# A change to a kernel

A Trainium2 kernel in Tile. Each change is traced through the code before it is run; then its result is given, and at the end why.

## The inputs

From the reference program:

~~~python
D_MODEL = 1024
BATCH = 1
SEQ = 512
DEPTH = 2
N_A_LAYERS = DEPTH // 2
N_B_LAYERS = DEPTH - N_A_LAYERS
CHUNK = 128
A_WIDTH = D_MODEL
A_GROUPS = 8
A_GROUP_DIM = A_WIDTH // A_GROUPS
HEAD_DIM = 64
N_Q_HEADS = D_MODEL // HEAD_DIM
N_KV_HEADS = 4
GQA_GROUP = N_Q_HEADS // N_KV_HEADS
WINDOW = 128
BLOCK = 128
D_FF = 2816
CONV_WIDTH = 3
PLE_DIM = 256
EPS = 1e-6
kernel_name = "yoco_gmlp_swa_sink_hybrid"
_drawn_inputs = setup_inputs
def setup_inputs(seed: int = 0) -> dict:
    key = jax.random.key(seed)
    ks = jax.random.split(key, 26)
    f32 = jnp.float32
    def nrm(k, shape, scale):
        return jax.random.normal(k, shape, f32) * scale
    def gain(k, shape):
        return 1.0 + 0.02 * jax.random.normal(k, shape, f32)
    d = D_MODEL
    return {
        "x": nrm(ks[0], (BATCH, SEQ, d), 1.0),
        "p": nrm(ks[1], (DEPTH, BATCH, SEQ, PLE_DIM), 1.0),
        "norm_mix": gain(ks[2], (DEPTH, d)),
        "norm_ffn": gain(ks[3], (DEPTH, d)),
        "norm_ple": gain(ks[4], (DEPTH, d)),
        "norm_kv": gain(ks[5], (d,)),
        "norm_final": gain(ks[6], (d,)),
        "a_w_in": nrm(ks[7], (N_A_LAYERS, d, 2 * A_WIDTH), d ** -0.5),
        "a_norm_v": gain(ks[8], (N_A_LAYERS, A_WIDTH)),
        "a_w_s": nrm(ks[9], (N_A_LAYERS, A_GROUPS, CHUNK, CHUNK), CHUNK ** -0.5),
        "a_b_s": 1.0 + nrm(ks[10], (N_A_LAYERS, A_GROUPS, CHUNK), 0.02),
        "a_w_out": nrm(ks[11], (N_A_LAYERS, A_WIDTH, d), A_WIDTH ** -0.5),
        "w_kv": nrm(ks[12], (d, 2 * N_KV_HEADS * HEAD_DIM), d ** -0.5),
        "b_w_q": nrm(ks[13], (N_B_LAYERS, d, N_Q_HEADS * HEAD_DIM), d ** -0.5),
        "b_sinks": nrm(ks[14], (N_B_LAYERS, N_Q_HEADS), 0.5),
        "b_w_o": nrm(ks[15], (N_B_LAYERS, N_Q_HEADS * HEAD_DIM, d), (N_Q_HEADS * HEAD_DIM) ** -0.5),
        "f_w_up": nrm(ks[16], (DEPTH, d, 2 * D_FF), d ** -0.5),
        "f_conv_w": nrm(ks[17], (DEPTH, CONV_WIDTH, 2 * D_FF), CONV_WIDTH ** -0.5),
        "f_conv_b": nrm(ks[18], (DEPTH, 2 * D_FF), 0.01),
        "f_w_down": nrm(ks[19], (DEPTH, D_FF, d), D_FF ** -0.5),
        "ple_w_in": nrm(ks[20], (DEPTH, PLE_DIM, d), PLE_DIM ** -0.5),
        "ple_w_gate": nrm(ks[21], (DEPTH, d, d), d ** -0.5),
        "ple_b_gate": nrm(ks[22], (DEPTH, d), 0.01),
    }
def setup_inputs(seed=0):
    import zlib
    import numpy as np
    out = dict(_drawn_inputs(seed))
    spreads = {}
    factors = {'norm_mix': 3.428,
     'norm_ffn': 3.746,
     'norm_ple': 64.0,
     'norm_kv': 8.0,
     'norm_final': 7.486,
     'a_norm_v': 7.98,
     'a_b_s': 5.419,
     'b_sinks': 22.768,
     'f_conv_b': 7.294,
     'ple_b_gate': 64.0}
    for name, (base, spread) in spreads.items():
        noise = np.random.default_rng([zlib.crc32(name.encode()), seed]).standard_normal(out[name].shape)
        drawn = base * np.exp(spread * noise) if base else spread * noise
        out[name] = __import__('jax').numpy.asarray(drawn.astype(out[name].dtype))
    for name, factor in factors.items():
        out[name] = (out[name] * factor).astype(out[name].dtype)
    return out
~~~

## The kernel

This version passes the check below. Parts that the changes do not touch are left out, as marked.

~~~python
from contextlib import ExitStack
import concourse.bass as bass
import concourse.tile as tile
from concourse import mybir
from concourse._compat import with_exitstack
from concourse.masks import make_identity
F32 = mybir.dt.float32
F32R = mybir.dt.float32r
AF = mybir.ActivationFunctionType
ALU = mybir.AluOpType
P = 128
D = 1024
S = 512
KD = D // P
NC = S // P
FF = 2816
NJ = FF // P
PARTS = [(0, 8), (8, 15), (15, 22)]
SLOTS = 9
N = S // 2
HEADS = 16
HD = 64
GROUPS = 4
GQ = HEADS // GROUPS
EPS = 1e-6
FAR = 1e37
VEC = {}
# ... lines 28 to 35 left out
NVEC = _at
UNIT = 1024
WBUFS = 4
FIRST = [(0, 0, 1), (1, 0, 1), (0, 1, 2), (1, 1, 2), (0, 2, 4), (0, 4, 8), (1, 2, 4), (1, 4, 8)]
IDLE = 9
@with_exitstack
def tile_yoco(ctx: ExitStack, tc: tile.TileContext, t, out: bass.AP, out_b: bass.AP):
    nc = tc.nc
    const = ctx.enter_context(tc.tile_pool(name="const", bufs=1))
    hp = ctx.enter_context(tc.tile_pool(name="hp", bufs=1))
    xp = ctx.enter_context(tc.tile_pool(name="xp", bufs=1))
    ap = ctx.enter_context(tc.tile_pool(name="arena", bufs=1))
    wp = ctx.enter_context(tc.tile_pool(name="wp", bufs=1))
    mp = ctx.enter_context(tc.tile_pool(name="mp", bufs=1))
    tp = ctx.enter_context(tc.tile_pool(name="tp", bufs=2))
    mmp = ctx.enter_context(tc.tile_pool(name="mmp", bufs=8, space=bass.MemoryType.PSUM))
    def psum(name):
        return mmp.tile([P, S], F32, tag="mm", name=name)
    pieces, paired = [], set()
    def plan(ap_, n, cols, own=None):
        if own and len(own) > 1:
            m = n // len(own)
            cuts = [(q * m, m) for q in range(len(own))]
        else:
            m = n if n <= UNIT else (n // cols + 1) // 2 * cols
            cuts = [(0, m), (m, n - m)] if m < n else [(0, n)]
        pieces.append((ap_, n, cuts, own))
    def plan_cols(w, n_chunks, kk, cols=256, k0=0):
        for c in range(n_chunks):
            plan(w[c, :, k0 * cols : (k0 + kk) * cols], kk * cols, cols)
    def plan_pair(w, k0, k1, own=None):
        paired.add(len(pieces))
        plan(w[:, :, k0 * 256 : k1 * 256].rearrange("c p m -> p c m"), (k1 - k0) * S, S, own)
    def plan_ffn(l):
        for i, (j0, j1) in enumerate(PARTS):
            if i == 0:
                plan_cols(t["w_up"][l], j1, KD)
            else:
                plan_cols(t["w_up"][l, j0 + 1 : j1], j1 - j0 - 1, KD)
            if i + 1 < len(PARTS):
                plan_cols(t["w_up"][l, j1 : j1 + 1], 1, KD)
            else:
                plan(t["pT"][l], 2 * S, S, own=[(mp, "m4", "m5")])
                plan_cols(t["w_pin"][l], 2, 4)
            plan_cols(t["w_down"][l], 4, j1 - j0, k0=j0)
    for q, k0, k1 in FIRST:
        plan_pair(t["w_v"][2 * q : 2 * q + 2], k0, k1)
    plan_cols(t["w_u"], 4, KD)
    plan_cols(t["w_out"], 4, KD)
    plan_ffn(0)
    plan_cols(t["w_gate"][0], 4, KD)
    plan_cols(t["w_kv"][0:1], 1, KD)
    plan_cols(t["w_q"][0:1], 1, KD)
    plan_cols(t["w_kv"][1:2], 1, KD)
    plan_cols(t["w_q"][1:4], 3, KD)
    plan_cols(t["w_o"], 4, KD)
    plan_ffn(1)
    free = [j % SLOTS for j in range(NJ, NJ + 8)]
    for c in range(2):
        for k0 in (0, 4):
            plan_pair(t["w_gate"][1, 2 * c : 2 * c + 2], k0, k0 + 4,
                      [(ap, f"ah{q}", f"al{q}") for q in free[k0 : k0 + 4]] if c else None)
    units = [(i, q, lo, n) for i, p in enumerate(pieces) for q, (lo, n) in enumerate(p[2])]
    raws, ready = {}, {}
    state = {"raw": 0, "unit": 0, "next": 0, "tags": [0, 1, 2], "turn": 0, "pt": 0}
    def load(upto, queue=nc.sync):
        while state["raw"] < min(upto, len(pieces)):
            j = state["raw"]
            a, m = pieces[j][:2]
            tags = state["tags"]
            r = wp.tile([P, 2 * UNIT], F32, tag=f"r{tags[state['turn'] % len(tags)]}", bufs=1, name=f"wraw{j}")
            state["turn"] += 1
            queue.dma_start(r[:, :m].rearrange("p (c m) -> p c m", c=2) if j in paired else r[:, :m], a)
            raws[j] = r
            state["raw"] += 1
    def pump(upto):
        while state["unit"] < min(upto, len(units)):
            i, q, lo, n = units[state["unit"]]
            load(i + 1)
            u = state["unit"]
            own = pieces[i][3]
            if own:
                pool, *tags = own[q]
                wh, wl = (pool.tile([P, n], F32R, tag=tg, name=f"own{u}_{tg}") for tg in tags)
            else:
                wh = wp.tile([P, UNIT], F32R, tag="wh", bufs=WBUFS, name=f"wh{u}")
                wl = wp.tile([P, UNIT], F32R, tag="wl", bufs=WBUFS, name=f"wl{u}")
            if i in paired:
                whole = raws[i][:, : pieces[i][1]].rearrange("p (c k n) -> p k c n", c=2, n=256)
                src = whole[:, lo // S : (lo + n) // S]
                hi, low = (x[:, :n].rearrange("p (k c n) -> p k c n", c=2, n=256) for x in (wh, wl))
            else:
                src, hi, low = raws[i][:, lo : lo + n], wh[:, :n], wl[:, :n]
            if u == 0:
                nc.vector.tensor_copy(hi, src)
            else:
                nc.scalar.copy(hi, src)
            nc.vector.tensor_sub(low, src, hi.bitcast(F32))
            ready[u] = (wh, wl, n)
            state["unit"] += 1
    def take():
        u = state["next"]
        pump(u + 1)
        state["next"] += 1
        return ready.pop(u)
    def chunk(cols, kk, ahead=WBUFS):
        pump(state["next"] + ahead)
        parts = []
        while len(parts) < kk:
            wh, wl, n = take()
            parts += [(wh, wl, j * cols) for j in range(n // cols)]
        assert len(parts) == kk
        return parts
    def mm3(ps, parts, xs, c0, n=P, first=True, last=True):
        for k, ((wh, wl, off), (xh, xl)) in enumerate(zip(parts, xs)):
            a, b = off + c0, off + c0 + n
            st = first and k == 0
            en = last and k == len(parts) - 1
            nc.tensor.matmul(ps, wh[:, a:b], xh, start=st, stop=False)
            nc.tensor.matmul(ps, wh[:, a:b], xl, start=False, stop=False)
            nc.tensor.matmul(ps, wl[:, a:b], xh, start=False, stop=en)
    def mm3t(ps, xs, parts, c0, n, tok, first=True, last=True):
        for k, ((wh, wl, off), (xh, xl)) in enumerate(zip(parts, xs)):
            a, b = off + c0, off + c0 + n
            s = slice(tok * P, (tok + 1) * P)
            st = first and k == 0
            en = last and k == len(parts) - 1
            nc.tensor.matmul(ps, xh[:, s], wh[:, a:b], start=st, stop=False)
            nc.tensor.matmul(ps, xl[:, s], wh[:, a:b], start=False, stop=False)
            nc.tensor.matmul(ps, xh[:, s], wl[:, a:b], start=False, stop=en)
    vec = const.tile([P, NVEC], F32, name="vec")
    def v(name, i):
        c = VEC[name] + i
        return vec[:, c : c + 1]
    h = [hp.tile([P, S], F32, tag=f"h{k}", name=f"h{k}") for k in range(KD)]
    nc.sync.dma_start(vec[:, :KD], t["vec"][:, :KD])
    load(1, nc.scalar)
    for c in range(2):
        nc.sync.dma_start(h[0][:, c * N : (c + 1) * N], t["xT"][0][:, c * N : (c + 1) * N])
    load(2)
    nc.sync.dma_start(h[1], t["xT"][1])
    load(3)
    nc.sync.dma_start(h[2], t["xT"][2])
    nc.sync.dma_start(h[3], t["xT"][3])
    load(4)
    for k in range(4, KD):
        nc.sync.dma_start(h[k], t["xT"][k])
        if k == 5:
            load(5)
    nc.sync.dma_start(vec[:, KD:], t["vec"][:, KD:])
    idle = tp.tile([P, P], F32R, tag="sq", name="idle")
    nc.vector.memset(idle.bitcast(F32), 1.0)
    one = const.tile([P, 1], F32, name="one")
    nc.vector.memset(one, 1.0)
    ones = const.tile([P, P], F32R, name="ones")
    nc.vector.tensor_copy(ones, one.to_broadcast([P, P]))
    nc.scalar.activation(const.tile([P, 1], F32, name="warm"), one, AF.Copy, scale=one)
    ps = psum("idle").rearrange("p (a b) -> p a b", a=4)
# ... lines 194 to 196 left out
    mean = const.tile([P, 1], F32, name="mean")
    nc.vector.memset(mean, 1.0 / D)
    minus_half = const.tile([P, NC], F32, name="minus_half")
    nc.vector.memset(minus_half, -0.5)
    ident = const.tile([P, P], F32, name="ident")
    make_identity(nc, ident)
    alike = const.tile([P, 4, 32], F32, name="alike")
    for q in range(4):
        s = slice(32 * q, 32 * (q + 1))
        nc.vector.tensor_scalar_mul(alike[s], ident[s, s].rearrange("p (o t) -> p o t", o=1).to_broadcast([32, 4, 32]),
                                    1.0 / D)
    def split_scaled(src, g, hi, lo):
        nc.scalar.activation(hi, src, AF.Copy, scale=g)
        nc.vector.scalar_tensor_tensor(lo, src, g, hi.bitcast(F32), op0=ALU.mult, op1=ALU.subtract)
    def split(src, hi, lo):
        nc.scalar.copy(hi, src)
        nc.vector.tensor_sub(lo, src, hi.bitcast(F32))
    def xtiles(pool, pre, tags):
        res = []
        for k in range(KD):
            hi = pool.tile([P, S], F32R, tag=f"{tags}h{k}", name=f"{pre}h{k}")
            lo = pool.tile([P, S], F32R, tag=f"{tags}l{k}", name=f"{pre}l{k}")
            res.append((hi, lo))
        return res
    class Norm:
        def __init__(self, name, gains):
            self.name = name
            self.xs = [(xtiles(pool, f"{name}{i}", tags), g) for i, (pool, tags, g) in enumerate(gains)]
            self.acc = self.quarter = None
        def split(self, k, i):
            xs, g = self.xs[i]
            split_scaled(h[k], g(k), *xs[k])
        def square(self, k, eng=None):
            sq = tp.tile([P, S], F32, tag="sq", name=f"{self.name}sq{k}")
            nc.scalar.activation(sq, h[k], AF.Square)
            if self.acc is None:
                self.acc = sq
            else:
                acc = tp.tile([P, S], F32, tag="acc", name=f"{self.name}acc{k}")
                (eng or nc.gpsimd).tensor_add(acc, self.acc, sq)
                self.acc = acc
        def take(self, k):
            self.split(k, 0)
            self.square(k, nc.vector if k == KD - 1 else None)
        def turn(self):
            sq = tp.tile([P, S], F32, tag="sq", name=f"{self.name}turn")
            nc.vector.transpose(sq, self.acc)
            self.quarter = const.tile([P, S // 32], F32, tag="quarter", bufs=1, name=f"{self.name}quarter")
            nc.vector.tensor_reduce(self.quarter, sq.rearrange("p (b f) -> p b f", f=32),
                                    axis=mybir.AxisListType.X, op=ALU.add)
        def begin(self):
            if self.quarter is None:
                self.turn()
            ps = psum(f"{self.name}ms")[:, : S // 32]
            nc.tensor.matmul(ps, alike.rearrange("p a b -> p (a b)"), self.quarter, start=True, stop=True)
            ms = ps.rearrange("p (c r) -> p r c", r=4)
            self.rt = inv_root([(slice(32 * r, 32 * (r + 1)), ms[32 * r : 32 * (r + 1), r, :]) for r in range(4)],
                               self.name, n=NC)
            return self.rt
        def rstd(self):
            r = tp.tile([P, S], F32, tag="rstd", name=f"{self.name}rstd")
            nc.scalar.copy(r, spread(self.rt, NC, self.name))
            return r
    def inv_root(ms, name, scale=1.0, n=None):
        if n is None:
            n = ms.shape[1]
            ms = [(slice(None), ms)]
        m = const.tile([P, n], F32, tag=f"ms{n}", bufs=2, name=f"{name}m")
        for some, x in ms:
            nc.vector.tensor_scalar(m[some, :], x, scale, EPS, op0=ALU.mult, op1=ALU.add)
        r = const.tile([P, n], F32, tag=f"rt{n}", bufs=2, name=f"{name}rt")
        nc.gpsimd.tensor_tensor(r, m, minus_half[:, :n], op=ALU.pow)
        return r
    def spread(r, n, name):
        dh = tp.tile([P, n, P], F32R, tag="acc", name=f"{name}dh")
        dl = tp.tile([P, n, P], F32R, tag="acc", name=f"{name}dl")
        ps = psum(f"{name}sp")[:, : n * P]
        rh = const.tile([P, n], F32R, tag=f"rh{n}", bufs=1, name=f"{name}rh")
        nc.vector.tensor_copy(rh, r)
        rl = const.tile([P, n], F32, tag=f"rl{n}", bufs=1, name=f"{name}rl")
# ... lines 277 to 280 left out
        for d, st, en in ((dh, True, False), (dl, False, True)):
            nc.tensor.matmul(ps, ones, d.rearrange("p a b -> p (a b)"), start=st, stop=en)
        return ps
    def slope(hd):
        return 2.0 ** (-8.0 * (hd + 1) / HEADS)
    def gain(name, l=0):
        return lambda k: v(name, l * KD + k)
    def dense_add(xs, kk, norm):
        for c in range(4):
            parts = chunk(256, kk)
            for j in range(2):
                m = 2 * c + j
                ps = psum(f"d{m}")
                mm3(ps, parts, xs, j * P)
                nc.vector.tensor_add(h[m], h[m], ps)
                if norm is not None:
                    norm.take(m)
    def ffn(l, norm, nxt):
        xs = norm.xs[0][0]
        rstds = []
        def up(j):
# ... lines 302 to 309 left out
            for s, ps in enumerate(pss):
                hs = tp.tile([P, S], F32, tag="hs", name=f"hs{j}_{s}")
# ... lines 312 to 314 left out
                c = tp.tile([P, S], F32, tag=f"c{s}", name=f"c{j}_{s}")
# ... lines 316 to 319 left out
            a = tp.tile([P, S], F32, tag="sg", name=f"a{j}")
            nc.scalar.activation(a, cs[0], AF.Silu)
            nc.vector.tensor_mul(a, a, cs[1])
            hi = ap.tile([P, S], F32R, tag=f"ah{j % SLOTS}", name=f"ah{j}")
            lo = ap.tile([P, S], F32R, tag=f"al{j % SLOTS}", name=f"al{j}")
            split(a, hi, lo)
            return hi, lo
        act = [up(0)]
        pe = None
        for i, (j0, j1) in enumerate(PARTS):
            act += [up(j) for j in range(j0 + 1, j1)]
            last = j1 == NJ
            if last:
                pe = ple_in_both() if l else ple_in(l)
            nact = [] if last else [up(j1)]
            dense_add(act, j1 - j0, nxt if last else None)
            act = nact
        return pe
    def ple_in(l):
        pw = chunk(S, 2)
        px = [(a[:, o : o + S], b[:, o : o + S]) for a, b, o in pw]
        pe = []
        for c in range(2):
            parts = chunk(256, 4)
            for q in range(2):
                pq = mp.tile([P, 2, S], F32, tag=f"m{2 * c + q}", name=f"pe{c}_{q}")
                for j in range(2):
                    ps = psum(f"pin{c}_{q}_{j}")
                    mm3(ps, parts[2 * q : 2 * q + 2], px, j * P)
                    nc.scalar.copy(pq[:, j, :], ps)
                    pe.append(pq[:, j, :])
        return pe
    def ple_in_both():
# ... lines 353 to 356 left out
        for c in range(2):
            parts = chunk(256, 4)
            pf = mp.tile([P, 4, N], F32, tag=f"m{c}", name=f"pef{c}")
# ... lines 360 to 365 left out
            for i in range(2):
                if c == 0:
                    tok.append(mp.tile([P, D], F32, tag=f"m{2 + i}", name=f"pet{i}"))
# ... lines 369 to 376 left out
    def ple(l, norm, nxt, pe):
        xs = norm.xs[0][0]
        rstd, held = None, []
        for c in range(4):
            parts = chunk(256, KD)
            for j in range(2):
# ... lines 383 to 387 left out
                if c or j:
                    for m, ps in held:
                        z = tp.tile([P, S], F32, tag="hs", name=f"z{m}")
                        nc.vector.tensor_mul(z, ps, rstd)
                        sg = tp.tile([P, S], F32, tag="sg", name=f"gs{m}")
# ... lines 393 to 399 left out
    zv = [mp.tile([P, D], F32, tag=f"m{c}", name=f"zv{c}") for c in range(NC)]
    vps = [[psum(f"v{q}_{c}") for c in range(NC)] for q in range(2)]
    def rows_in(k):
        if k:
            n0.split(k, 0)
        else:
            for c in range(2):
                s = slice(c * N, (c + 1) * N)
                split_scaled(h[0][:, s], v("norm_mix", 0), *(x[:, s] for x in xs[0]))
# ... lines 409 to 433 left out
    near = const.tile([P, P], F32, name="near")
    nc.gpsimd.iota(near, pattern=[[1, P]], base=0, channel_multiplier=-1, allow_small_or_imprecise_dtypes=True)
    back = const.tile([P, P], F32, name="back")
    nc.gpsimd.memset(back, -1.0 * P)
    nc.gpsimd.affine_select(out=back, in_=back, pattern=[[1, P]], compare_op=ALU.is_ge,
                            fill=0.0, base=-1, channel_multiplier=-1)
    far = const.tile([P, P], F32, name="far")
    nc.gpsimd.tensor_add(far, near, back)
    nc.gpsimd.affine_select(out=near, in_=near, pattern=[[-1, P]], compare_op=ALU.is_ge,
                            fill=-FAR, base=0, channel_multiplier=1)
    own = const.tile([P, P], F32, name="own")
    nc.gpsimd.memset(own, 1.0)
    nc.gpsimd.affine_select(out=own, in_=own, pattern=[[-1, P]], compare_op=ALU.is_ge,
                            fill=0.0, base=0, channel_multiplier=1)
    qscale = const.tile([P, KD], F32, name="qscale")
    for hd in range(HEADS):
        nc.gpsimd.memset(qscale[hd % 2 * HD : (hd % 2 + 1) * HD, hd // 2 : hd // 2 + 1], 1.0 / (8.0 * slope(hd)))
    wsT = mp.tile([P, 8, P], F32, tag="m4", name="wsT")
    nc.sync.dma_start(wsT, t["wsT"])
    bS = mp.tile([P, 8, P], F32, tag="m5", name="bS")
    nc.sync.dma_start(bS.rearrange("p a b -> p (a b)"), t["b_s"].partition_broadcast(P))
    sink = const.tile([P, HEADS], F32, name="sink")
    nc.sync.dma_start(sink, t["sinks"].partition_broadcast(P))
    nsink = const.tile([P, HEADS], F32, name="nsink")
    nc.gpsimd.tensor_scalar_mul(nsink, sink, -1.0)
    nc.gpsimd.affine_select(out=wsT, in_=wsT, pattern=[[0, 8], [1, P]], compare_op=ALU.is_ge,
                            fill=0.0, base=0, channel_multiplier=-1)
    ssv = const.tile([P, NC, 2], F32, name="ssv")
    for q in range(2):
        for c in range(NC):
            z = zv[c][:, q * S : (q + 1) * S]
            nc.scalar.activation(z, vps[q][c], AF.Gelu_apprx_tanh, scale=rt[:, c : c + 1])
            sq = tp.tile([P, S], F32, tag="sq", name=f"vsq{q}_{c}")
# ... lines 467 to 469 left out
    sv = const.tile([P, NC], F32, name="sv")
    nc.vector.tensor_reduce(sv, ssv, axis=mybir.AxisListType.X, op=ALU.add)
    rv = inv_root(sv, "v", 1.0 / D)
    for c in range(NC):
        nc.vector.tensor_scalar_mul(zv[c], zv[c], rv[:, c : c + 1])
    us = []
    for c in range(4):
# ... lines 477 to 480 left out
        for j in range(2):
            m = 2 * c + j
            ps = ups[j]
            z = tp.tile([P, S], F32, tag="hs", name=f"uz{m}")
            nc.vector.tensor_mul(z, ps, rstd)
            u = tp.tile([P, S], F32, tag="sg", name=f"u{m}")
# ... lines 487 to 491 left out
            s = tp.tile([P, S], F32, tag="c0", name=f"s{m}")
# ... lines 493 to 496 left out
            hi = ap.tile([P, S], F32R, tag=f"ah{m}", name=f"ush{m}")
            lo = ap.tile([P, S], F32R, tag=f"al{m}", name=f"usl{m}")
            split(u, hi, lo)
            us.append((hi, lo))
    nf = Norm("nf0", [(xp, "x", gain("norm_ffn", 0))])
    dense_add(us, KD, nf)
    dram = ctx.enter_context(tc.tile_pool(name="dram", bufs=1, space=bass.MemoryType.DRAM))
    lines = dram.tile([KD, 2, P], F32, name="lines")
    turned = const.tile([KD, 2, P], F32, name="turned")
    ps = psum("turned")
# ... lines 507 to 509 left out
    nc.vector.tensor_copy(turned, ps[:KD, : 2 * P].rearrange("m (i p) -> m i p", i=2))
    nc.sync.dma_start(lines, turned)
    npl = Norm("np0", [(xp, "x", gain("norm_ple", 0))])
    pe = ffn(0, nf, npl)
# ... lines 514 to 516 left out
    at = ctx.enter_context(tc.tile_pool(name="at", bufs=1))
    kh = [mp.tile([P, 2, S], F32R, tag=f"m{j}", name=f"kh{j}") for j in range(2)]
    kl = [mp.tile([P, 2, S], F32R, tag=f"m{2 + j}", name=f"kl{j}") for j in range(2)]
    sides = [slice(0, HD), slice(HD, P)]
    parts = chunk(256, KD)
    kps = [psum(f"k{j}") for j in range(2)]
    for k0, k1 in ((0, 6), (6, KD)):
        for j in range(2):
            mm3(kps[j], parts[k0:k1], xkv[k0:k1], j * P, first=k0 == 0, last=k1 == KD)
    for k in range(KD):
        nm.split(k, 1)
        if k == 3:
            nm.turn()
    rt = nm.begin()
    state["tags"] = [0, 1]
    parts = chunk(256, KD)
    qps = [psum(f"q0_{j}") for j in range(2)]
# ... lines 534 to 536 left out
    for j in range(2):
        kf = tp.tile([P, S], F32, tag="acc", name=f"kf{j}")
        nc.vector.tensor_mul(kf, kps[j], rstd)
        for e in range(2):
            nc.scalar.copy(kh[j][sides[e], e, :], kf[sides[e], :])
            nc.sync.dma_start(kh[j][sides[1 - e], e, :].bitcast(F32), kh[j][sides[e], e, :].bitcast(F32))
        for e in range(2):
            nc.vector.tensor_sub(kl[j][sides[e], e, :], kf[sides[e], :], kh[j][sides[e], e, :].bitcast(F32))
            nc.sync.dma_start(kl[j][sides[1 - e], e, :].bitcast(F32), kl[j][sides[e], e, :].bitcast(F32))
    def queries(ps, g, j):
        qf = tp.tile([P, S], F32, tag="sq", name=f"qf{g}_{j}")
        m = 2 * g + j
        nc.vector.scalar_tensor_tensor(qf, ps, qscale[:, m : m + 1], rstd, op0=ALU.mult, op1=ALU.mult)
        res = [tp.tile([P, S], F32R, tag=("hs", "sg", "c0", "c1")[2 * j + e], name=f"q{g}_{j}_{e}")
               for e in range(2)]
        if g == 0:
            for e, q in enumerate(res):
                me, it = sides[e], sides[1 - e]
                nc.scalar.copy(q[me, :], qf[me, :])
                nc.vector.tensor_sub(q[it, :], qf[me, :], q[me, :].bitcast(F32))
            return res
        hi = tp.tile([P, S], F32, tag="acc", name=f"qhi{g}_{j}")
        nc.scalar.copy(hi.bitcast(F32R), qf)
        nc.vector.tensor_sub(qf.bitcast(F32R), qf, hi)
        for e, q in enumerate(res):
            me, it = sides[e], sides[1 - e]
            nc.sync.dma_start(q[me, :].bitcast(F32), hi[me, :])
            nc.sync.dma_start(q[it, :].bitcast(F32), qf[me, :])
        return res
    qs = {0: []}
    for j in range(2):
        qs[0] += queries(qps[j], 0, j)
    vt = wp.tile([P, NC, GROUPS, 2, HD], F32R, tag="r2", bufs=1, name="vt")
    nrt = const.tile([P, NC], F32, name="nrt")
    nc.vector.tensor_scalar_mul(nrt, rt, -1.0)
    prs = mp.tile([P, 2, GQ, P + 1], F32, tag="m4", name="prs")
    diffs, vdt = [], {}
    def differences():
        for g in range(GROUPS):
            pool, tag = (ap, f"ah{5 + g}") if g < GROUPS - 1 else (mp, "m5")
            diffs.append(pool.tile([P, NC - 1, 2, HD], F32R, tag=tag, name=f"diff{g}"))
        for g in range(GROUPS):
            for c in range(1, NC):
                dh, dl = (diffs[g][:, c - 1, x, :] for x in range(2))
                src = vdt[c][:, g * HD : (g + 1) * HD]
                nc.gpsimd.tensor_copy(dh, src)
                nc.gpsimd.tensor_sub(dl, src, dh.bitcast(F32))
    box = {}
    def values(c):
        if c == 0:
            box["v"] = chunk(256, KD)
        ps = psum(f"vv{c}")
# ... lines 589 to 594 left out
        if c:
            d = vdt[c] = tp.tile([P, 2 * P], F32, tag="rstd" if c == 3 else "acc", name=f"vd{c}")
# ... lines 597 to 600 left out
    def project(g, j, k0, k1):
        if j == 0 and k0 == 0:
            box["q"] = chunk(256, KD, ahead=2)
            qs[g] = []
        if k0 == 0:
            box["qp"] = psum(f"q{g}_{j}")
        mm3(box["qp"], box["q"][k0:k1], xq[k0:k1], j * P, first=k0 == 0, last=k1 == KD)
        if k1 == KD:
            qs[g] += queries(box["qp"], g, j)
    def merge(m, k0, k1):
        if m // 2 not in box:
            box[m // 2] = chunk(256, KD, ahead=2)
        if k0 == 0:
            box[f"o{m}"] = psum(f"o{m}")
        mm3(box[f"o{m}"], box[m // 2][k0:k1], o2[k0:k1], m % 2 * P, first=k0 == 0, last=k1 == KD)
        box[f"k{m}"] = k1
    def more():
        pump(state["unit"] + 1)
    beside = {
        -1: [(values, 0), (values, 1), (values, 2), (values, 3), (differences,)],
        0: [(project, 1, 0, 0, 8), (more,)],
        1: [(project, 1, 1, 0, 8), (more,)],
        2: [(project, 2, 0, 0, 4)],
        3: [(project, 2, 0, 4, 8), (more,)],
        4: [(project, 2, 1, 0, 4), (more,)],
        5: [(project, 2, 1, 4, 8)],
        6: [(project, 3, 0, 0, 4), (more,)],
        7: [(project, 3, 0, 4, 8), (more,)],
        8: [(project, 3, 1, 0, 4)],
        9: [(project, 3, 1, 4, 8)],
        10: [(merge, 0, 0, 3), (more,)],
        11: [(merge, 0, 3, 4), (merge, 1, 0, 2), (more,)],
        12: [(merge, 1, 2, 4), (merge, 2, 0, 1)],
        13: [(merge, 2, 1, 4)],
        14: [(merge, 0, 4, 6), (merge, 1, 4, 6)],
        15: [(merge, 2, 4, 6)],
        16: [(merge, 3, 0, 6)],
        17: [(merge, 4, 0, 6)],
    }
    def fill(i):
        for f, *args in beside.get(i, []):
            f(*args)
    o2 = [[ap.tile([P, S], F32R, tag=f"a{x}{m}", name=f"o{x}{m}") for x in "hl"] for m in range(KD)]
    steps = [(g, n) for g in range(GROUPS) for n in range(NC)]
    live = {}
    def both(x):
        return x.rearrange("p (o k) -> p o k", o=1).to_broadcast([P, 2, P])
    def scores(i):
        g, n = steps[i]
        nk = 2 * P if n else P
        t0 = (n - 1) * P if n else 0
        pr = prs[:, i % 2]
        nc.gpsimd.tensor_copy(pr[:, :, P], nsink[:, GQ * g : GQ * (g + 1)])
        neg = at.tile([P, GQ], F32, tag="neg", bufs=2, name=f"neg{i}")
        for b in range(2):
            sc = psum(f"sc{i}_{b}").rearrange("p (e h k) -> p e h k", e=2, h=2)
            for j in range(2):
                o = sc[:, j].rearrange("p h k -> p (h k)")[:, :nk]
                q = qs[g][2 * b + j][:, n * P : (n + 1) * P]
                nc.tensor.matmul(o, q, kh[g // 2][:, g % 2, t0 : t0 + nk], start=True, stop=False)
                nc.tensor.matmul(o, q, kl[g // 2][:, g % 2, t0 : t0 + nk], start=False, stop=True)
            if n:
                nc.vector.copy_predicated(sc[:, :, 0, :], both(own.bitcast(mybir.dt.int32)), sc[:, :, 1, :])
            for j in range(2):
                e = 2 * b + j
                hd = GQ * g + e
                nc.vector.tensor_tensor_reduce(out=pr[:, e, :P], in0=far if n else near, in1=sc[:, j, 0, :],
                                               scale=-slope(hd), scalar=nsink[:, hd : hd + 1],
                                               op0=ALU.add, op1=ALU.min, accum_out=neg[:, e : e + 1])
        sm = at.tile([P, GQ], F32, tag="sm", bufs=2, name=f"sm{i}")
        for e in range(GQ):
            nc.scalar.activation(pr[:, e, :], pr[:, e, :], AF.Exp, bias=neg[:, e : e + 1], scale=-1.0,
                                 accum_out=sm[:, e : e + 1])
        live[i] = (pr, sm)
    def weights(i):
        pr, sm = live[i]
        ds = at.tile([P, GQ], F32, tag="ds", bufs=2, name=f"ds{i}")
        nc.vector.reciprocal(ds, sm)
        a = pr[:, :, :P]
        nc.vector.tensor_mul(a, a, ds.rearrange("p (e o) -> p e o", o=1).to_broadcast([P, GQ, P]))
        live[i] = pr
    def pair(name):
        q = state["pt"] = (state["pt"] + 1) % 3
        if q == 2:
            return [ap.tile([P, S], F32R, tag=f"a{x}{SLOTS - 1}", name=f"{name}{x}") for x in "hl"]
        return [pts4[:, 2 * q, :], pts4[:, 2 * q + 1, :]]
    def turn(i):
        g, n = steps[i]
        pr = live[i]
        tr = psum(f"tr{i}")
        for e in range(GQ):
            nc.tensor.transpose(tr[:, e * P : (e + 1) * P], pr[:, e, :P], ident)
        ph, pl = pair(f"p{i}")
        split(tr, ph, pl)
        live[i] = [(ph, pl)]
        if n:
            uh, ul = pair(f"u{i}")
            w = "p (e t) -> p e t"
            for u, p_ in ((uh, ph), (ul, pl)):
                nc.gpsimd.affine_select(out=u.rearrange(w, e=GQ), in_=p_.rearrange(w, e=GQ).bitcast(F32),
                                        pattern=[[0, GQ], [-1, P]], compare_op=ALU.is_ge, fill=0.0, base=-1,
                                        channel_multiplier=1)
            live[i].append((uh, ul))
    def mix(i):
        g, n = steps[i]
        pts = live.pop(i)
        ps = psum(f"pv{i}")
        todo = []
        for b, halves in enumerate(pts):
            both_halves = (diffs[g][:, n - 1] if b else vt[:, n, g]).rearrange("p a d -> p (a d)")
            todo += [(both_halves, x) for x in halves]
        for j, (lhs, rhs) in enumerate(todo):
            nc.tensor.matmul(ps, lhs, rhs, start=j == 0, stop=j == len(todo) - 1)
        o = side[:, 2 * S + i % 2 * N : 2 * S + (i % 2 + 1) * N].rearrange("p (b t) -> p b t", b=2)
        two = [side[sides[0], x * S : (x + 1) * S] for x in range(2)]
        for x in range(2):
            nc.scalar.copy(two[x], ps[sides[x], :])
        a, low = (x.rearrange("p (b e t) -> p e b t", b=2, e=2) for x in two)
        for e in range(2):
            nc.gpsimd.tensor_add(o[sides[e]], a[:, e], low[:, e])
        cols = slice(n * P, (n + 1) * P)
        for b in range(2):
            oh, ol = o2[2 * g + b]
            nc.scalar.copy(oh[:, cols], o[:, b, :])
            (nc.vector if i == last - 1 else nc.gpsimd).tensor_sub(ol[:, cols], o[:, b, :], oh[:, cols].bitcast(F32))
    last = len(steps)
    side = at.tile([P, 4 * S], F32, tag="vtl", name="side")
    fill(-1)
    state["tags"] = [0]
    pts4 = wp.tile([P, 4, S], F32R, tag="r1", bufs=1, name="pts4")
    for i in range(last + 2):
        if i < last:
            with tc.high_priority():
                scores(i)
        if i <= last:
            fill(i)
        if i >= 2:
            mix(i - 2)
        if i > last:
            fill(i)
        if 0 <= i - 1 < last:
            with tc.high_priority():
                turn(i - 1)
        if i < last:
            with tc.high_priority():
                weights(i)
    state["tags"] = [0, 1, 2]
    nf = Norm("nf1", [(xp, "x", gain("norm_ffn", 1))])
    for c in range(4):
        for m in (2 * c, 2 * c + 1):
            merge(m, box.get(f"k{m}", 0), KD)
            nc.vector.tensor_add(h[m], h[m], box[f"o{m}"])
            nf.take(m)
    npl = Norm("np1", [(xp, "x", gain("norm_ple", 1))])
    pef, pet = ffn(1, nf, npl)
    xs = npl.xs[0][0]
    half = slice(0, N)
    first = [(a[:, half], b[:, half]) for a, b in xs]
    facc = {}
    def gated(m, ps):
        z = tp.tile([P, N], F32, tag="hs", name=f"z{m}")
        nc.vector.tensor_mul(z, ps, rstd[:, half])
        sg = tp.tile([P, N], F32, tag="sg", name=f"gs{m}")
# ... lines 764 to 767 left out
        sq = tp.tile([P, N], F32, tag="sq", name=f"fsq{m}")
# ... lines 769 to 771 left out
        else:
            a = tp.tile([P, N], F32, tag="c0", name=f"facc{m}")
            nc.gpsimd.tensor_add(a, facc[0], sq)
            facc[0] = a
    parts = chunk(S, KD)
    pss = [psum(f"gate{m}")[:, :N] for m in range(4)]
    for m in range(4):
        mm3(pss[m], parts[:6], first[:6], m * P, last=False)
    rt = npl.begin()
    for m in range(4):
        mm3(pss[m], parts[6:], first[6:], m * P, first=False)
    turned_h = at.tile([P, 4 * S], F32, tag="vtl", name="hT")
    hT = [[turned_h[:, (2 * i + q) * S : (2 * i + q + 1) * S] for q in range(2)] for i in range(2)]
    for i in range(2):
# ... lines 786 to 789 left out
        for q in range(2):
            ps = psum(f"ht{i}_{q}")
            for m in range(4):
                nc.tensor.transpose(ps[:, m * P : (m + 1) * P], h[4 * q + m][:, N + i * P : N + (i + 1) * P], ident)
            nc.scalar.copy(hT[i][q], ps)
    parts2 = chunk(S, KD, ahead=2 * WBUFS)
    for m in range(4):
        ps = psum(f"gate{4 + m}")[:, :N]
        mm3(ps, parts2, first, m * P)
        gated(4 + m, ps)
    y = wp.tile([P, KD, N], F32, tag="r0", bufs=1, name="y")
    for m in range(KD):
        nc.scalar.activation(y[:, m, :], h[m][:, half], AF.Copy, scale=v("norm_final", m))
    brow, grow = (mp.tile([P, D], F32, tag=tag, name=f"row_{tag}") for tag in ("m4", "m5"))
    for i, r in enumerate((brow, grow)):
        nc.sync.dma_start(r.rearrange("p (m q) -> p m q", m=KD), lines[:, i, :].partition_broadcast(P))
    rows, whole = (tp.tile([P, S], F32R, tag="c1", name=f"rows{i}") for i in range(2))
    whole_f = whole.bitcast(F32)
    nc.gpsimd.memset(rows.bitcast(F32), 0.0)
    nc.vector.reciprocal(whole_f[:, 3 * P :], rstd[:, 3 * P :])
    for n, a, at0, lows in ((P, whole_f[:, 3 * P :], 0, 64), (2 * P, brow[:, D - 2 * P :], P, 32)):
        cols = slice(at0, at0 + n)
        nc.scalar.copy(whole[:, cols], a)
        for q in (0, 32, 64):
            if q == lows:
                nc.vector.tensor_sub(rows[q : q + 1, cols], a[q : q + 1], whole_f[q : q + 1, cols])
            else:
                nc.scalar.copy(rows[q : q + 1, cols], a[q : q + 1])
    ssq = const.tile([P, 2, 4], F32, name="ssq")
    total = const.tile([P, 4], F32, name="total")
    rfin = const.tile([P, 2], F32, name="rfin")
    yt = [wp.tile([P, D], F32, tag=f"r{1 + i}", bufs=1, name=f"yt{i}") for i in range(2)]
    cuts = [[(0, 512), (512, 512)], [(0, 512), (512, 256), (768, 256)]]
    def gate_t(i, n):
        c0, w = cuts[i][n]
        ps = psum(f"gt{i}_{n}")[:, :w]
        end = i == 1 and n == len(cuts[i]) - 1
        if end:
            nc.tensor.matmul(ps, rows[:, :P], rows[:, P : 3 * P], start=True, stop=False)
        mm3t(ps, xs, parts2 if c0 >= S else parts, c0 % S, w, 2 + i, first=not end)
        return ps
    def gated_t(i, n, ps):
        c0, w = cuts[i][n]
        end = i == 1 and n == len(cuts[i]) - 1
        r = rt[:, 2 + i : 3 + i]
        sg = tp.tile([P, w], F32, tag="sg", name=f"st{i}_{n}")
        if end:
            nc.scalar.activation(sg, ps, AF.Sigmoid, scale=r)
        else:
            z = tp.tile([P, w], F32, tag="hs", name=f"zt{i}_{n}")
# ... lines 840 to 844 left out
        sq = tp.tile([P, w], F32, tag="sq", name=f"sqt{i}_{n}")
        if i == 0 or n == 0:
            nc.scalar.activation(sq, hm, AF.Square, accum_out=ssq[:, i, n : n + 1])
        else:
            if n == 1:
                nc.vector.tensor_scalar(total[:, :1], ssq[:, 1, :1], 1.0 / D, EPS, op0=ALU.mult, op1=ALU.add)
            nc.vector.tensor_tensor_reduce(out=sq, in0=hm, in1=hm, scale=1.0 / D, scalar=total[:, n - 1 : n],
                                           op0=ALU.mult, op1=ALU.add, accum_out=total[:, n : n + 1])
        (nc.vector if i else nc.gpsimd).tensor_mul(yt[i][:, c0 : c0 + w], hm, grow[:, c0 : c0 + w])
    def final_t(i):
        if i:
            r = rfin[:, :1]
            nc.gpsimd.tensor_tensor(r, total[:, 2:3], minus_half[:, :1], op=ALU.pow)
        else:
            nc.vector.tensor_reduce(total[:, 3:], ssq[:, 0, :2], axis=mybir.AxisListType.X, op=ALU.add)
            r = inv_root(total[:, 3:], "fin1", 1.0 / D)
        for c0, c1 in ((0, 384), (384, 640), (640, D)):
# ... lines 862 to 864 left out
            else:
                nc.scalar.activation(y, y, AF.Copy, scale=r)
            (nc.sync if c0 else nc.scalar).dma_start(out_b[i, :, c0:c1], y)
    def final_root():
        ps = psum("fms")
        for c in range(N // P):
            nc.tensor.matmul(ps[:, c : c + 1], facc[0][:, c * P : (c + 1) * P], mean, start=True, stop=True)
        return inv_root(ps[:, : N // P], "fin0")
    def final(root):
        r = spread(root, N // P, "fin0")
        for m in range(0, KD, 4):
            nc.vector.tensor_mul(y[:, m : m + 4, :], y[:, m : m + 4, :],
                                 r.rearrange("p (o t) -> p o t", o=1).to_broadcast([P, 4, N]))
            for q in (m, m + 2):
                nc.sync.dma_start(out[q : q + 2].rearrange("k p s -> p k s"), y[:, q : q + 2, :])
    gated_t(0, 0, gate_t(0, 0))
    root = final_root()
    ps = gate_t(0, 1)
# ... lines 883 to 888 left out
def _layout(inputs):
    import numpy as np
    a = {k: np.asarray(x) for k, x in inputs.items()}
    def rows(w):
        return w.reshape(w.shape[0] // P, P, w.shape[1]).transpose(1, 0, 2)
    def cols(w, n=256):
        r = rows(w)
        return r.reshape(P, r.shape[1], -1, n).transpose(2, 0, 1, 3).reshape(w.shape[1] // n, P, -1)
    def per_feature(x):
        return x.reshape(-1, P).T
# ... lines 899 to 924 left out
def kernel(**inputs):
# ... lines 926 to 930 left out
    for name, a in _layout(inputs).items():
        arrays[f"in_{name}"] = a
        args[name] = nc.dram_tensor(f"in_{name}", a.shape, mybir.dt.from_np(a.dtype), kind="ExternalInput").ap()
    out = nc.dram_tensor("out_0", (KD, P, S // 2), F32, kind="ExternalOutput").ap()
    out_b = nc.dram_tensor("out_1", (NC // 2, P, D), F32, kind="ExternalOutput").ap()
# ... lines 936 to 941 left out
~~~

## The check

Each version is built for the chip and then run in the instruction-level simulator with its race detector on. The run must end, and the outputs must be finite and agree with the reference within bounds. A version can fail by a data race, a semaphore race, a deadlock, NaN or inf, wrong values, a read of memory that it has not written, or a refusal by the build. The simulator fills memory that was never written with NaN and refuses most reads of bytes that still belong to an earlier tile. Tile gives a tile its slot at its first write; tiles of one tag take their slots in the order in which the code first writes them, while other ready work may be reordered; a deadlock over slots is found when the kernel is built.

## Change 1, to the kernel above

~~~diff
--- before.py
+++ after.py
@@ -88,6 +88,7 @@
     plan_cols(t["w_q"][0:1], 1, KD)
     plan_cols(t["w_kv"][1:2], 1, KD)
     plan_cols(t["w_q"][1:4], 3, KD)
+    outs = len(pieces)
     plan_cols(t["w_o"], 4, KD)
     plan_ffn(1)
     free = [j % SLOTS for j in range(NJ, NJ + 8)]
@@ -97,7 +98,11 @@
                       [(ap, f"ah{q}", f"al{q}") for q in free[k0 : k0 + 4]] if c else None)
     units = [(i, q, lo, n) for i, p in enumerate(pieces) for q, (lo, n) in enumerate(p[2])]
     raws, ready = {}, {}
-    state = {"raw": 0, "unit": 0, "next": 0, "tags": [0, 1, 2], "turn": 0, "pt": 0}
+    state = {"raw": 0, "unit": 0, "next": 0, "tags": [0, 1, 2], "turn": 0, "pt": 0, "split": None, "sent": {}}
+    def behind(ins, front):
+        tc.add_manual_dep(ins.ins, front.ins.name,
+                          mybir.DependencyInfo(mybir.DependencyClass.NoSync, mybir.DependencyReason.DATA),
+                          reason="order")
     def load(upto, queue=nc.sync):
         while state["raw"] < min(upto, len(pieces)):
             j = state["raw"]
@@ -105,7 +110,9 @@
             tags = state["tags"]
             r = wp.tile([P, 2 * UNIT], F32, tag=f"r{tags[state['turn'] % len(tags)]}", bufs=1, name=f"wraw{j}")
             state["turn"] += 1
-            queue.dma_start(r[:, :m].rearrange("p (c m) -> p c m", c=2) if j in paired else r[:, :m], a)
+            ins = queue.dma_start(r[:, :m].rearrange("p (c m) -> p c m", c=2) if j in paired else r[:, :m], a)
+            for front in state["sent"].pop(j, []):
+                behind(ins, front)
             raws[j] = r
             state["raw"] += 1
     def pump(upto):
@@ -209,8 +216,9 @@
         nc.scalar.activation(hi, src, AF.Copy, scale=g)
         nc.vector.scalar_tensor_tensor(lo, src, g, hi.bitcast(F32), op0=ALU.mult, op1=ALU.subtract)
     def split(src, hi, lo):
-        nc.scalar.copy(hi, src)
+        ins = nc.scalar.copy(hi, src)
         nc.vector.tensor_sub(lo, src, hi.bitcast(F32))
+        return ins
     def xtiles(pool, pre, tags):
         res = []
         for k in range(KD):
@@ -560,8 +568,10 @@
         nc.vector.tensor_sub(qf.bitcast(F32R), qf, hi)
         for e, q in enumerate(res):
             me, it = sides[e], sides[1 - e]
-            nc.sync.dma_start(q[me, :].bitcast(F32), hi[me, :])
-            nc.sync.dma_start(q[it, :].bitcast(F32), qf[me, :])
+            sent = [nc.sync.dma_start(q[me, :].bitcast(F32), hi[me, :]),
+                    nc.sync.dma_start(q[it, :].bitcast(F32), qf[me, :])]
+            if g > 1 and j:
+                state["sent"].setdefault(outs + g - 1, []).extend(sent)
         return res
     qs = {0: []}
     for j in range(2):
@@ -628,14 +638,14 @@
         7: [(project, 3, 0, 4, 8), (more,)],
         8: [(project, 3, 1, 0, 4)],
         9: [(project, 3, 1, 4, 8)],
-        10: [(merge, 0, 0, 3), (more,)],
-        11: [(merge, 0, 3, 4), (merge, 1, 0, 2), (more,)],
-        12: [(merge, 1, 2, 4), (merge, 2, 0, 1)],
-        13: [(merge, 2, 1, 4)],
-        14: [(merge, 0, 4, 6), (merge, 1, 4, 6)],
-        15: [(merge, 2, 4, 6)],
-        16: [(merge, 3, 0, 6)],
-        17: [(merge, 4, 0, 6)],
+        10: [(merge, 0, 0, 2), (merge, 1, 0, 2), (more,)],
+        11: [(merge, 2, 0, 2), (merge, 3, 0, 2), (more,)],
+        12: [(merge, 0, 2, 4), (merge, 1, 2, 4), (more,)],
+        13: [(merge, 2, 2, 4), (merge, 3, 2, 3)],
+        14: [(merge, 3, 3, 4), (merge, 0, 4, 6), (merge, 1, 4, 6)],
+        15: [(merge, 2, 4, 6), (merge, 3, 4, 6)],
+        16: [(merge, 4, 0, 6)],
+        17: [(merge, 5, 0, 6)],
     }
     def fill(i):
         for f, *args in beside.get(i, []):
@@ -691,7 +701,7 @@
         for e in range(GQ):
             nc.tensor.transpose(tr[:, e * P : (e + 1) * P], pr[:, e, :P], ident)
         ph, pl = pair(f"p{i}")
-        split(tr, ph, pl)
+        state["split"] = split(tr, ph, pl)
         live[i] = [(ph, pl)]
         if n:
             uh, ul = pair(f"u{i}")
@@ -711,19 +721,27 @@
             todo += [(both_halves, x) for x in halves]
         for j, (lhs, rhs) in enumerate(todo):
             nc.tensor.matmul(ps, lhs, rhs, start=j == 0, stop=j == len(todo) - 1)
+        low = side[sides[0], i % 2 * S : (i % 2 + 1) * S]
+        nc.scalar.copy(low, ps[sides[1], :])
         o = side[:, 2 * S + i % 2 * N : 2 * S + (i % 2 + 1) * N].rearrange("p (b t) -> p b t", b=2)
-        two = [side[sides[0], x * S : (x + 1) * S] for x in range(2)]
-        for x in range(2):
-            nc.scalar.copy(two[x], ps[sides[x], :])
-        a, low = (x.rearrange("p (b e t) -> p e b t", b=2, e=2) for x in two)
-        for e in range(2):
-            nc.gpsimd.tensor_add(o[sides[e]], a[:, e], low[:, e])
+        a, low = (x.rearrange("p (b e t) -> p e b t", b=2, e=2) for x in (ps[sides[0], :], low))
+        own_a = side[sides[0], 3 * S + i % 2 * N : 3 * S + (i % 2 + 1) * N].rearrange("p (b t) -> p b t", b=2)
+        nc.scalar.copy(own_a, a[:, 0])
+        nc.vector.tensor_add(o[sides[1]], a[:, 1], low[:, 1])
+        nc.gpsimd.tensor_add(o[sides[0]], own_a, low[:, 0])
+        live[i] = o
+    def finish(i):
+        g, n = steps[i]
+        o = live.pop(i)
         cols = slice(n * P, (n + 1) * P)
         for b in range(2):
             oh, ol = o2[2 * g + b]
-            nc.scalar.copy(oh[:, cols], o[:, b, :])
+            ins = nc.scalar.copy(oh[:, cols], o[:, b, :])
+            if i + 3 < LATE:
+                behind(ins, state["split"])
             (nc.vector if i == last - 1 else nc.gpsimd).tensor_sub(ol[:, cols], o[:, b, :], oh[:, cols].bitcast(F32))
     last = len(steps)
+    LATE = last - 2
     side = at.tile([P, 4 * S], F32, tag="vtl", name="side")
     fill(-1)
     state["tags"] = [0]
@@ -732,15 +750,21 @@
         if i < last:
             with tc.high_priority():
                 scores(i)
+        if LATE <= i < last + 1:
+            finish(i - 3)
         if i <= last:
             fill(i)
         if i >= 2:
             mix(i - 2)
+        if i - 2 >= last - 2:
+            finish(i - 2)
         if i > last:
             fill(i)
         if 0 <= i - 1 < last:
             with tc.high_priority():
                 turn(i - 1)
+        if 3 <= i < LATE:
+            finish(i - 3)
         if i < last:
             with tc.high_priority():
                 weights(i)
~~~

### Trace

1. The diff by hunk.
 - `outs = len(pieces)`: index of the first `w_o` piece.
 - `state` gains `split` and `sent`; `behind` adds a NoSync edge.
 - `load` keeps its DMA and pops `sent[j]`.
 - `split` returns its ScalarE copy.
 - `queries` records its two DMAs for g > 1, j = 1.
 - `beside` rows 10 to 17 are reordered: PSUM tag "mm" (8 banks), tags `wh`/`wl` (4 slots).
 - `turn` stores the split.
 - `mix` changes its `side` regions, reads PSUM from VectorE and leaves `o` in `live`.
 - `finish` is new and writes `o2`.
 - The loop places `finish`.

2. Does each `finish` run exactly once, with its `o` present? `last` = 16 and `LATE` = 14; i runs 0 to 17. `3 <= i < LATE` gives finish(0) to finish(10). `LATE <= i < last + 1` gives finish(11), (12), (13). `i - 2 >= last - 2` gives finish(14) at i = 16 and finish(15) at i = 17. That is sixteen calls. mix(k) runs at i = k + 2 and sets `live[i] = o`; finish(k) follows at k + 3 for k ≤ 13, or directly after the mix for 14 and 15. `LATE` is assigned before the loop calls anything that reads it. Each pop finds its entry.

3. Does `side` overlap itself? S = 512, N = 256, width 2048. `low` takes partitions 0–63, columns 0–511 or 512–1023. `o` takes 1024–1279 or 1280–1535, all partitions. `own_a` takes 1536–1791 or 1792–2047, partitions 0–63. All are disjoint. Parity: at i = 5, mix(3) writes o parity 1 and then finish(2) reads parity 0; mix(4) rewrites parity 0 only at i = 6, after it in code. At i = 14, finish(11) precedes mix(12), and mix(13) at i = 15 is the next user of parity 1. At i = 16: finish(13), mix(14), finish(14). Tile tracks the hazards of this one tile, so the reuse is ordered.

4. New operands in `mix`. `ps[sides[0], :]` becomes [64, e, b, t] = [64, 2, 2, 128]; `a[:, 0]` is [64, 2, 128], as is `own_a`. `low` is rebound, but the generator's source tuple is evaluated at once with the SBUF slice. `nc.vector.tensor_add(o[sides[1]], a[:, 1], low[:, 1])` has one PSUM input and one SBUF input. The Trainium skill, in the PSUM page, permits VectorE at most one PSUM tensor input, so this is within it. Having only one SBUF input, it is not the two-quadrant form either. The GpSimd add takes `own_a` and `low[:, 0]`, both SBUF, so no PSUM reaches GpSimd. Partitions 0–63 and 64–127 of `o` are both written before `oh` copies `o[:, b, :]`. ScalarE and VectorE both read the pv bank; Tile serializes same-bank access by two engines.

5. Does any merge read `o2` before it is written? `o2[2g], o2[2g+1]` are complete after finish(4g + 3). Rows 10 and 11 use k < 2: finish(3) ran at i = 6. Rows 12 and 13 use k < 4: finish(7) ran at i = 10. Row 14 uses k < 6: finish(11) is called at i = 14 before `fill(i)`. The closing loop uses k = 6, 7 after finish(15). The early `finish` for i ≥ `LATE` is what closes row 14.

6. Accumulation ranges. m = 0, 1: 0–2, 2–4, 4–6. m = 2: the same. m = 3: 0–2, 2–3, 3–4, 4–6. m = 4 and 5: 0–6. The tail starts at `box.get(f"k{m}", 0)`, so 6–8, or 0–8 for m = 6, 7. `first=k0 == 0` holds once per bank and `last` once. No k is lost or doubled.

7. PSUM slots. Held banks: o0, o1 at i = 10; four from i = 11; o4 at 16; o5 at 17, six in all. Two or more remain for `sc`, `tr` and `pv`, each of which is released by its own readers without needing another open one. In the tail m = 0 to 5 are released before o6 is first written. What remains is whether o4's first write, which precedes pv14 in tag order, can be stuck on weights.

8. Weight slots; can they form a cycle? Each `w_o` piece is 2048 columns, two units (a: k 0–3, b: k 4–7), with four slots. Tracing `more`: rows 6 and 7 prefetch o0a, o0b; row 10 takes them, then `more` writes o1a. In row 11, merge(2) calls `chunk(…, ahead=2)`, writing o1b after w_q[3] was released by row 9; its `more` then writes o2a, and row 12's `more` writes o2b. With o0a, o0b, o1a, o1b in the slots, o2a needs o0a, last read by merge(0, 2, 4) and merge(1, 2, 4) in row 12. o2b needs one more: o1a is last read by merge(3, 3, 4) in row 14. o0b stays until the tail, but slots are allocated from a free pool, so o2b need not wait for that particular one.

9. Continuing: merge(4, 0, 6) at i = 16 uses o2a and o2b, both obtainable with only finish(7) complete. So o4's first write does not depend on pv14, tr15 or pv15. o2b need not wait for o0b, whose reader merge(0, 6, 8) needs finish(15): the release of o1a in row 14 serves it. Unit o3a comes only in the tail, after o0b is freed by m = 0, 1.

10. Raw tiles: `tags` = [0], so o2's raw enters r0 after both o1 units are split and stays until o2b is split, after row 14. No other piece is loaded in between, because `load(i + 1)` stops at that piece.

11. NoSync edges. `sent` keys are outs+1 for g = 2 and outs+2 for g = 3. queries(2, 1) is traced at i = 5 and o1's load at i = 10; queries(3, 1) at i = 9 and o2's load at i = 11. Both ends are on `nc.sync` and point backwards in code. The edge only orders issue, and no data relies on it. finish(i − 3) for i < 14 follows turn(i − 1) in the same iteration, and both copies are on ScalarE. turn(i − 1) needs older mixes only, never that finish. These edges cannot close a loop.

12. `o2` tags: o2[5] to o2[7] share ah5 to ah7 with diffs 0 to 2, last read by mix(3), mix(7), mix(11). Their first writes are finish(8), (12), (12), later in code. These release in order.

13. Weighing: no data, range or operand fault was found. Left-out lines of `values` and others are untouched by the diff. The riskiest new access is the early merge(4, 0, 6) with its prefetched o2b, closed by `14: [(merge, 3, 3, 4), …` freeing o1a to the pool; next is row 14's read of `o2[4:6]`, closed by `finish(i - 3)` before `fill(i)`. The forecast is a pass, with a slot deadlock as the remaining risk.

Verdict before the run: it passes the check (chance of passing: 85 in 100).

### Result

The version passed the check. It also gave the right result on a Trainium2 chip.

## Why change 1 passed

A near version read memory that it had not written, or went out of bounds:

~~~text
RuntimeError: Attempt to read data for sbuf tensor oh2_4466 (id: 740) accessed memory that's potentially conflicting with
  - n10h2_3865 (line 222, id: 614)
~~~

From that version to this one:

~~~diff
--- before.py
+++ after.py
@@ -89,4 +89,5 @@
     plan_cols(t["w_kv"][1:2], 1, KD)
     plan_cols(t["w_q"][1:4], 3, KD)
+    outs = len(pieces)
     plan_cols(t["w_o"], 4, KD)
     plan_ffn(1)
@@ -98,5 +99,5 @@
     units = [(i, q, lo, n) for i, p in enumerate(pieces) for q, (lo, n) in enumerate(p[2])]
     raws, ready = {}, {}
-    state = {"raw": 0, "unit": 0, "next": 0, "tags": [0, 1, 2], "turn": 0, "pt": 0, "split": None}
+    state = {"raw": 0, "unit": 0, "next": 0, "tags": [0, 1, 2], "turn": 0, "pt": 0, "split": None, "sent": {}}
     def behind(ins, front):
         tc.add_manual_dep(ins.ins, front.ins.name,
@@ -110,5 +111,7 @@
             r = wp.tile([P, 2 * UNIT], F32, tag=f"r{tags[state['turn'] % len(tags)]}", bufs=1, name=f"wraw{j}")
             state["turn"] += 1
-            queue.dma_start(r[:, :m].rearrange("p (c m) -> p c m", c=2) if j in paired else r[:, :m], a)
+            ins = queue.dma_start(r[:, :m].rearrange("p (c m) -> p c m", c=2) if j in paired else r[:, :m], a)
+            for front in state["sent"].pop(j, []):
+                behind(ins, front)
             raws[j] = r
             state["raw"] += 1
@@ -566,6 +569,8 @@
         for e, q in enumerate(res):
             me, it = sides[e], sides[1 - e]
-            nc.sync.dma_start(q[me, :].bitcast(F32), hi[me, :])
-            nc.sync.dma_start(q[it, :].bitcast(F32), qf[me, :])
+            sent = [nc.sync.dma_start(q[me, :].bitcast(F32), hi[me, :]),
+                    nc.sync.dma_start(q[it, :].bitcast(F32), qf[me, :])]
+            if g > 1 and j:
+                state["sent"].setdefault(outs + g - 1, []).extend(sent)
         return res
     qs = {0: []}
@@ -634,12 +639,12 @@
         8: [(project, 3, 1, 0, 4)],
         9: [(project, 3, 1, 4, 8)],
-        10: [(merge, 0, 0, 3), (more,)],
-        11: [(merge, 0, 3, 4), (merge, 1, 0, 2), (more,)],
-        12: [(merge, 1, 2, 4), (merge, 2, 0, 1)],
-        13: [(merge, 2, 1, 4)],
-        14: [(merge, 0, 4, 6), (merge, 1, 4, 6)],
-        15: [(merge, 2, 4, 6)],
-        16: [(merge, 3, 0, 6)],
-        17: [(merge, 4, 0, 6)],
+        10: [(merge, 0, 0, 2), (merge, 1, 0, 2), (more,)],
+        11: [(merge, 2, 0, 2), (merge, 3, 0, 2), (more,)],
+        12: [(merge, 0, 2, 4), (merge, 1, 2, 4), (more,)],
+        13: [(merge, 2, 2, 4), (merge, 3, 2, 3)],
+        14: [(merge, 3, 3, 4), (merge, 0, 4, 6), (merge, 1, 4, 6)],
+        15: [(merge, 2, 4, 6), (merge, 3, 4, 6)],
+        16: [(merge, 4, 0, 6)],
+        17: [(merge, 5, 0, 6)],
     }
     def fill(i):
~~~

The place closest to breaking is a merge reading `o2` before all four column blocks exist. The new loop moves those writes from `mix` to `finish`, and for `3 <= i < LATE` runs `finish(i - 3)` after `fill(i)`. `finish(7)`, the writer of columns 384 to 511 of `o2[2]` and `o2[3]`, therefore runs at i = 10 behind that iteration's merges.

Here row 10 is `(merge, 0, 0, 2), (merge, 1, 0, 2)`: it reads `o2[0]` and `o2[1]`, complete since `finish(3)` at i = 6. k = 2 and 3 are first read in row 12. Row 14 reads k = 4 and 5 only after `finish(11)`, because `if LATE <= i < last + 1` puts it ahead of `fill(i)`.

The near version had row 10 as `(merge, 0, 0, 3)`. Its k = 2 matmuls on `oh2` take all 512 columns with the last 128 unwritten. The message names the pair: `oh2` against `n10h2`, the earlier tile there. The message does not name the reading instruction, but in the printed code those matmuls are the only reads of those columns of `oh2` placed before `finish(7)`. The same row was safe in the kernel before the change, since `mix(7)` wrote those columns at i = 9.

The deciding rule is the check's: most reads of bytes that still belong to an earlier tile are refused, and the message reports such a read. The write order comes from the code.

The trace in hindsight. The forecast was right. Step 5 decided it: it sets each row's largest k against the `finish` that completes it, including `finish(7)` at i = 10 and row 14 behind `finish(11)`. Recounted, the sixteen `finish` calls, the `side` ranges, the merge ranges and the unit order from o0a to o2b all hold. Step 1 miscounts one thing: `queries` with g > 1 and j = 1 records four DMAs, two for each `e`, not two. The verdict does not rest on that count, since every one of these edges points backwards in code on `nc.sync`. Step 13 ranked the weight slots above the `o2` reads, yet the near version broke on an `o2` read. Steps 8 and 9 rested on slots coming from a free pool; the successful build settles that doubt about a slot cycle. The chip run gave the right result as well.

To carry over. When writes are moved to a later call in a software-pipelined loop, recheck each reader placed by iteration number against the iteration and the position inside it where the last block is now written.
